# A change to a kernel

A Trainium2 kernel in raw Bass. Each change is traced through the code before it is run; then its result is given, and at the end why.

## The inputs

From the reference program:

~~~python
D_MODEL = 2048
BATCH = 1
SEQ = 256
DEPTH = 2
GRID_W = 64
CTX_LEN = 256
HD = 64
H_A = 8
D_A = H_A * HD
H_B = 12
HKV_B = 4
D_B = H_B * HD
KV_B = HKV_B * HD
H_C = 6
NOPE_C = 128
ROPE_DIM = 64
QK_C = NOPE_C + ROPE_DIM
V_C = 128
D_C = H_C * V_C
Q_LORA = 768
KV_LORA = 512
D_MIX = D_A + D_B + D_C
N_IN = 3 * D_A + D_B + 2 * KV_B + Q_LORA + KV_LORA + ROPE_DIM + D_MIX
NA_ROWS = 8
NA_COLS = 16
SW_WINDOW = 128
SW_BLOCK = 128
Q_BLOCK = 128
ROPE_BASE = 10000.0
ADA_SCALE = 0.5
EPS = 1e-6
NEG_INF = -1e30
DEPTH_2 = 1
MEM_LEN = 256
SG_CHUNK = 128
SG_GROUPS = 8
SG_WIDTH = D_MODEL // 2
SG_GROUP_DIM = SG_WIDTH // SG_GROUPS
GLA_HEADS = 4
GLA_DK = D_MODEL // 2
GLA_DV = D_MODEL
GLA_HEAD_K = GLA_DK // GLA_HEADS
GLA_HEAD_V = GLA_DV // GLA_HEADS
GLA_GATE_RANK = 16
GLA_TAU = 16.0
GLA_CHUNK = 64
GLA_LOG_DECAY_MIN = -1.0
XA_HEADS = 4
XA_HEAD_DIM = 128
XA_WIDTH = XA_HEADS * XA_HEAD_DIM
D_FF = 5632
CONV_WIDTH = 3
_drawn_inputs = setup_inputs
def setup_inputs(seed=0):
    out = dict(first_inputs(seed))
    for name, value in second_inputs(seed + 1).items():
        if name != "x":
            out[name + "_2"] = value
    return out
def setup_inputs(seed=0):
    import zlib
    import numpy as np
    out = dict(_drawn_inputs(seed))
    spreads = {}
    factors = {'norm_w': 8.0,
     'b_ada': 8.0,
     'qn_a': 8.0,
     'kn_a': 8.0,
     'rpb_a': 8.0,
     'qn_b': 8.0,
     'kn_b': 8.0,
     'sink_b': 8.0,
     'qa_norm': 8.0,
     'kva_norm': 8.0,
     'w_qb': 2.855,
     'qn_c': 8.0,
     'kn_c': 8.0,
     'sg_ln_b_2': 64.0,
     'ffn_conv_b_2': 31.608,
     'pre_norm_mix_2': 7.51,
     'sg_ln_g_2': 8.0,
     'sg_b_2': 8.0,
     'gla_w_gate2_2': 8.0,
     'gla_b_gate_2': 24.45,
     'gla_norm_g_2': 8.0,
     'post_norm_mix_2': 8.0,
     'pre_norm_xa_2': 8.0,
     'mem_norm_g_2': 8.0,
     'post_norm_xa_2': 8.0,
     'pre_norm_ffn_2': 8.0,
     'post_norm_ffn_2': 8.0}
    for name, (base, spread) in spreads.items():
        noise = np.random.default_rng([zlib.crc32(name.encode()), seed]).standard_normal(out[name].shape)
        drawn = base * np.exp(spread * noise) if base else spread * noise
        out[name] = __import__('jax').numpy.asarray(drawn.astype(out[name].dtype))
    for name, factor in factors.items():
        out[name] = (out[name] * factor).astype(out[name].dtype)
    return out
~~~

## The kernel

This version passes the check below. Parts that the changes do not touch are left out, as marked.

~~~python
from contextlib import ExitStack
import concourse.bass as bass
from concourse import mybir
F32 = mybir.dt.float32
F32R = mybir.dt.float32r
I32 = mybir.dt.int32
ACT = mybir.ActivationFunctionType
ALU = mybir.AluOpType
AX_X = mybir.AxisListType.X
P = 128
D = 2048
KT = D // P
LAYERS = 2
EPS = 1e-6
NB = 512
# ... lines 16 to 18 left out
QK_C = NOPE + ROPE
# ... lines 20 to 51 left out
    def s(self, i, j):
        return self.at[i, j][1]
# ... lines 54 to 64 left out
def build(nc, A, out, xs):
    ds = bass.ds
    ctx = ExitStack()
    with ctx:
# ... lines 69 to 83 left out
        WL = place("w_lo", RAW_SLOTS * SLOT, F32R, offset=raw_off).rearrange("p (s n) -> p s n", s=RAW_SLOTS)
        WH = place("w_hi", SPLIT_SLOTS * SLOT, F32R, offset=hi_off).rearrange("p (s n) -> p s n", s=SPLIT_SLOTS)
# ... lines 86 to 117 left out
        F = place("f_arena", 24832, F32, offset=f_off)
# ... lines 119 to 133 left out
        PTB = F[:, E0 + 5120:E0 + 6144].rearrange("p (b n) -> p b n", b=2)
# ... lines 135 to 149 left out
        CQT = F[:, E0:E0 + 3072].rearrange("p (k n) -> p k n", k=6)
        CKVT = F[:, E0 + 3072:E0 + 5120].rearrange("p (k n) -> p k n", k=4)
        QKC = F[:, E0 + 5120:E0 + 7168].rearrange("p (j n) -> p j n", j=4)
        CS = (U[:, :, 512:1024], U[:, :, CKV:CKV + NB])
        PBC, PTC = U[:, 0:2, 1024:1536], U[:, 2:4, 1024:1536]
# ... lines 155 to 164 left out
        HS = RA.rearrange("p (k x n) -> p k x n", k=KT, x=2)
# ... lines 166 to 168 left out
        PS = ctx.enter_context(nc.psum_tensor("ps", [P, 8, NB], F32))
# ... lines 170 to 184 left out
        pair_used, plain_used, mod_used = sem("pair_used"), sem("plain_used"), sem("mod_used")
        mod_half = sem("mod_half")
        acc_done, acc_free = sem("acc_done"), sem("acc_free")
        def rows(w):
            return w.rearrange("(k p) n -> p k n", p=P)
        PH, seq, kinds = {}, [], []
        count = dict(S=0, P=0, M=0)
        def phase(name, iters, chunks):
            PH[name] = Phase(iters, chunks)
        def put(name, i, j):
            k = PH[name].src[j][0]
            PH[name].at[i, j] = (len(seq), count[k])
            seq.append((PH[name], i, j))
            kinds.append((k, count[k]))
            count[k] += 1
        def blk(kind, w, kts, nch, c0=0, cols=NB, blk0=0):
            wr = rows(w)
            def src(j):
                return lambda i: wr[:, kts * j:kts * (j + 1), ds(c0 + (blk0 + i) * cols, cols)]
            return [(kind, kts, cols, src(j)) for j in range(nch)]
# ... lines 205 to 214 left out
        for k, p in enumerate(PLACES):
            HOSTED.setdefault(p, []).append((8 + k // 8, k % 8))
# ... lines 217 to 229 left out
        class Ada(Phase):
            def __init__(self, l):
                super().__init__(0, blk("M", w_ada[l], 2, 8))
                made = self.src
                self.src = [(k, kts, cols, lambda n, f=f: f(ADAQ[n - 8][1])) for k, kts, cols, f in made]
# ... lines 235 to 249 left out
                        put(f"c{l}", i, j)
                put_block(f"z{l}", b)
            for b in range(4):
                put_block(f"wout{l}", b)
        w2 = A["w_in_2"][0]
        def straight(name, iters, chunks):
            phase(name, iters, chunks)
            for i in range(iters):
                for j in range(len(chunks)):
                    put(name, i, j)
        straight("uv", 4, blk("S", w2, 2, 8))
        straight("ma", 4, blk("S", w2, 2, 8, ZMA) + blk("S", A["w_proj_a_2"][0], 2, 4))
        straight("glr", 1, blk("S", w2, 16, 1, ZGLR, GR))
        straight("qkvo", 12, blk("S", w2, 2, 8, ZQ0))
        straight("mb", 4, blk("S", w2, 2, 8, ZMB) + blk("S", A["w_proj_b_2"][0], 2, 8))
        straight("wo2", 4, blk("S", A["w_out_2"][0], 2, 8))
        straight("xk", 1, blk("S", A["xa_wk_2"][0], 2, 8))
        straight("xv", 1, blk("S", A["xa_wv_2"][0], 2, 8))
        straight("xq", 1, blk("S", A["xa_wq_2"][0], 2, 8))
        w_xo = rows(A["xa_wo_2"][0])
        def xo_src(j, b):
            return lambda i: w_xo[:, 2 * j:2 * j + 2, ds((2 * i + b) * NB, NB)]
        straight("xo", 2, [("S", 2, NB, xo_src(j, b)) for b in range(2) for j in range(2)])
        w_up = rows(A["ffn_w_up_2"][0])
        def up_src(j, b):
            return lambda i: w_up[:, 4 * (j % 4):4 * (j % 4) + 4, ds((2 * i + b) * 256 + j // 4 * FF, 256)]
        straight("up", 11, [("S", 4, 256, up_src(j, b)) for b in range(2) for j in range(8)])
        w_dn = rows(A["ffn_w_down_2"][0])
# ... lines 278 to 289 stand in the diff
        SQ0, sq = [], 0
        for l in range(LAYERS):
            SQ0.append([])
            for b in range(8):
                SQ0[l].append(sq)
                sq += 0 if b == 2 else WT[l][b]
            SQ0[l].append(sq)
        for l in range(LAYERS):
            T = 4 if l == 0 else 2
            acc(f"win{l}", WT[l])
            acc(f"kpe{l}", [1])
            acc(f"z{l}", [T])
            for b in range(1, 4):
                acc(f"c{l}", [4] * 2)
                acc(f"z{l}", [T])
            acc(f"wout{l}", [T] * 4)
        acc("uv", [2] * 4)
        acc("ma", [2] * 8)
        acc("glr", [1])
        for name, n in (("qkvo", 12), ("mb", 8), ("wo2", 4), ("xk", 1), ("xv", 1), ("xq", 1), ("xo", 4)):
            acc(name, [2] * n)
        acc("down", [2] * 4)
# ... lines 312 to 324 stand in the diff
        tr_done, tr_free, split_done = sem("tr_done"), sem("tr_free"), sem("split_done")
        tr_hi = sem("tr_hi")
        TRN, trc = {}, dict(n=0, tr_hi=0, split_done=0)
        def trs(name, n, counter="tr_hi"):
            TRN[name] = (trc["n"], trc.get(counter))
            trc["n"] += n
            if counter:
                trc[counter] += n
        trs("vc", 1, None)
        trs("vec", 1, None)
        for l in range(LAYERS):
            if l == 0:
                trs("h0", KT, "split_done")
                trs("flip0", 8, None)
            else:
                trs("flip1", 8, None)
                trs("h1", KT, "split_done")
            trs(f"kpe{l}", 1, None)
            trs(f"cq{l}", 10, None)
            trs(f"y{l}", KT)
            trs(f"gate{l}", 8 if l == 0 else 4, None)
        trs("h2", KT)
        trs("sgw", 2, None)
        trs("sg", 4, None)
        trs("ya", 8)
        trs("gl", 4, None)
        trs("yb", KT)
        trs("mg", KT)
        trs("mem", KT)
# ... lines 354 to 392 left out
        y_in, mem_in, pn_in, gw_in = sem("ya_ready"), sem("mem_in"), sem("post_gain_in"), sem("gate_w_in")
# ... lines 394 to 404 left out
        NORMS = ["h0", "ua0", "ub0", "uc0", "h1", "ua1", "ub1", "uc1", "h2", "ln", "gla", "mem", "p_mix", "hx", "p_xa", "hf", "p_ffn"]
        NI = {n: k for k, n in enumerate(NORMS)}
        SI = {n: k for k, n in enumerate(n for n in NORMS if n not in ("ua0", "ub0", "ua1", "ub1", "ln"))}
        XI = {n: k for k, n in enumerate(["h0", "h1", "h2", "mem", "hx", "hf"])}
        block = ctx.enter_context(nc.Block())
        X2 = X4[:, 0:2]
        MRG = F[:, 4096:8192].rearrange("p (t n) -> p t n", t=2)
# ... lines 412 to 418 left out
        SGT = F[:, T0 + 2048:T0 + 3072].rearrange("p (t n) -> p t n", t=2)
# ... lines 420 to 438 left out
        MEM = F[:, 14336:18432].rearrange("p (t n) -> p t n", t=2)
# ... lines 440 to 455 left out
        def _(sp):
# ... lines 457 to 464 left out
            for g, (ph, i, j) in enumerate(seq):
                kind, kts, cols, src = ph.src[j]
                if g >= RAW_SLOTS:
                    k, n = kinds[g - RAW_SLOTS]
                    sp.wait_ge({"S": pair_used, "P": plain_used, "M": mod_used}[k], n + 1)
                slot = RAW[:, ph.raw_slot(i, j), 0:kts * cols]
# ... lines 471 to 479 left out
        def _(pool):
# ... lines 481 to 511 left out
                    for hf in range(2):
                        qr = 2 * t2 + hf
                        o = (l * H_A * 15 + 7 - qr) * 31 - 48
                        for h in range(H_A):
                            src = bass.AP(t, o + h * 465, [[1, 64], [31, 4], [1, 64]])
                            dst = BREV[64 * hf:64 * hf + 64, t2, 256 * h:256 * h + 256].rearrange(
                                "p (r k) -> p r k", r=4)
                            pool.dma_start(dst, src).then_inc(brev_in, 16)
            pool.wait_ge(acc_free, AC["win0"][0][0] + 4)
            rpb_rows(0)
            pool.wait_ge(tr_free, TRN["y0"][0] + KT)
            pool.dma_start(X4[:, 0:2], xin).then_inc(x_in, 16)
            pool.dma_start(X4[:, 2:4], cin).then_inc(x_in, 16)
            pool.wait_ge(tr_free, TRN["gate0"][0] + 8)
            rpb_rows(1)
            for b in range(4):
                pool.wait_ge(x_added, 4 * b + 4)
                pool.dma_start(xsv[:, :, NB * b:NB * b + NB], X4[:, 0:2, NB * b:NB * b + NB]).then_inc(x_saved, 16)
            pool.wait_ge(tr_free, TRN["y1"][0] + KT)
            pool.wait_ge(x_saved, 64)
            pool.dma_start(X4[:, 0:2], xsv).then_inc(x_in, 16)
            pool.dma_start(CN[:, C_BLK:C_N], A["consts"][:, C_BLK:C_N]).then_inc(sg_in, 16)
            pool.dma_start(SGG[:, 0:SGW], A["sg_ln_g_2"][0].partition_broadcast(P)).then_inc(sg_in, 16)
            pool.dma_start(SGG[:, SGW:2 * SGW], A["sg_ln_b_2"][0].partition_broadcast(P)).then_inc(sg_in, 16)
            pool.dma_start(SGWR, A["sg_w_2"][0].rearrange("g t s -> t g s")).then_inc(sg_in, 16)
            pool.wait_ge(tr_free, TRN["ya"][0] + 8)
            pool.wait_ge(acc_free, AC["ma"][7][0] + 2)
            pool.dma_start(GWT[0:GR, :], A["gla_w_gate2_2"][0]).then_inc(gw_in, 16)
# ... lines 540 to 547 stand in the diff
            pool.wait_ge(mixed, 1)
            pool.dma_start(PN, A["post_norm_xa_2"][0].partition_broadcast(P)).then_inc(pn_in, 16)
            pool.wait_ge(acc_free, AC["down"][0][0] + 2)
            pool.dma_start(PNF, A["post_norm_ffn_2"][0].partition_broadcast(P)).then_inc(pn_in, 16)
        def act_hi(act, ph, i, j):
            n = ph.src[j][1] * ph.src[j][2]
            act.wait_ge(raw_full[ph.raw_slot(i, j)], ph.raw_full(i, j))
            s = ph.s(i, j)
            if not (s < SPLIT_SLOTS):
                act.wait_ge(pair_used, s - SPLIT_SLOTS + 1)
            nc.scalar.copy(WH[:, ph.s_slot(i, j), 0:n], RAW[:, ph.raw_slot(i, j), 0:n]).then_inc(hi_ready, 1)
        def dve_lo(dve, ph, i, j):
            n = ph.src[j][1] * ph.src[j][2]
            dve.wait_ge(hi_ready, ph.s(i, j) + 1)
            nc.vector.tensor_tensor(WL[:, ph.raw_slot(i, j), 0:n], RAW[:, ph.raw_slot(i, j), 0:n],
                                    WH[:, ph.s_slot(i, j), 0:n].bitcast(F32), ALU.subtract).then_inc(lo_ready, 1)
        def gemm_wait(eng, st, ti, T, ph, i, j):
            if ti < T - 1:
                eng.wait_ge(acc_done, st[1] + ti + 1)
            else:
                eng.wait_ge(pair_used, ph.s(i, j) + 1)
        def win_cols(l, b, t):
            if l == 1 and t >= 2 and b in (4, 5):
                return (256, 512) if b == 4 else (0, 256)
            return (0, NB)
        def pe_part(pe, ph, i, js, c, kts, cols, X, T, st, lo, hi, span=None):
            j = js[c]
            W = (WH[:, ph.s_slot(i, j)], WL[:, ph.raw_slot(i, j)])
            if lo == 0:
                pe.wait_ge(lo_ready, ph.s(i, j) + 1)
            for t in range(lo, hi):
                if c == 0:
                    v = need_free(st, t)
                    if v is not None:
                        pe.wait_ge(acc_free, v)
                a, z = span(t) if span else (0, cols)
                for kk in range(kts):
# ... lines 585 to 591 stand in the diff
            if hi == T:
                mm.then_inc(pair_used, 1)
        def pe_block_part(pe, ph, i, js, c, kts, cols, X, tiles, st):
            pe_part(pe, ph, i, js, c, kts, cols, X, len(tiles), st, 0, len(tiles))
        def pe_block(pe, ph, i, js, kts, cols, X, tiles, st):
            for c in range(len(js)):
                pe_block_part(pe, ph, i, js, c, kts, cols, X, tiles, st)
        def pe_with_sum(pe, name, l, b, c, T):
            ph, st, n = PH[f"{name}{l}"], AC[f"{name}{l}"][b], turned_at(f"{name}{l}", b, c)
            if n is None:
                pe_part(pe, ph, b, S8, c, 2, NB, x1, T, st, 0, T)
            else:
                pe_part(pe, ph, b, S8, c, 2, NB, x1, T, st, 0, T // 2)
                pe_ada_sum(pe, n, ACC[name])
                pe_part(pe, ph, b, S8, c, 2, NB, x1, T, st, T // 2, T)
        def pe_narrow(pe, ph, cols, X, st, lo=0, hi=KT):
            if lo == 0:
                pe.wait_ge(lo_ready, ph.s(0, 0) + 1)
                pe.wait_ge(acc_free, need_free(st, 0))
            W = (WH[:, ph.s_slot(0, 0)], WL[:, ph.raw_slot(0, 0)])
            for k in range(lo, hi):
                for q, (x, w) in enumerate(((0, 0), (0, 1), (1, 0))):
                    act_k = X[x][:, k, :]
                    m = P if cols == ROPE and k < KT - 1 else cols
                    mm = nc.tensor.matmul(PS[0:m, 0, 0:act_k.shape[1]],
                                          W[w][:, k * cols:k * cols + m], act_k,
                                          start=(k == 0 and q == 0), stop=(k == KT - 1 and q == 2),
                                          skip_group_check=(cols == ROPE))
            if hi == KT:
                mm.then_inc(pair_used, 1)
        def pe_ada_mul(pe, W, ci, n):
            if ci == 0 and n:
                pe.wait_ge(ada_row, n)
            for kk in range(2):
                k = 2 * ci + kk
                g = 32 * (k % ADAG)
                mm = nc.tensor.matmul(PS[g:g + 2, 7, :], SCT[:, k, :], W[:, kk * NB:(kk + 1) * NB],
# ... lines 629 to 636 left out
        def pe_ada_sum(pe, n, acc, to=ADAP):
# ... lines 638 to 643 left out
        def dve_ada(dve, n, ci, acc, halves=(0, 1)):
# ... lines 645 to 647 left out
            for kk in halves:
                if kk == 0:
# ... lines 650 to 652 left out
                k = 2 * ci + kk
                for st in range(streams(n)):
                    wk = w[:, kk * NB:(kk + 1) * NB]
# ... lines 656 to 660 left out
                if kk == 0:
# ... lines 662 to 665 left out
        def dve_ada_bias(dve, n, src=ADAP):
# ... lines 667 to 669 left out
            bias = BAT[:, ds(48 * l + 4 * b, 4)].unsqueeze(2).broadcast_to([P, 4, m])
            nc.vector.tensor_tensor(ADA[:, l, ds(4 * b, 4), 0:m], src[:, :, 0:m], bias, ALU.add).then_inc(ada_free, 1)
# ... lines 672 to 721 left out
        def dve_units(dve, L, nb, US, bias, dest, vdim, nsink=None, ahead=None):
# ... lines 723 to 791 left out
        def ab_mods(l):
# ... lines 793 to 795 left out
            for k, step in enumerate(parts):
# ... lines 797 to 799 left out
                for name, b, c, lo, hi in step:
                    if name != "win":
                        continue
                    halves = [(n, ci, kk) for n, ci in hosted(f"win{l}", b, c) for kk in range(2)]
# ... lines 804 to 829 left out
        def c_parts(l):
            T = 4 if l == 0 else 2
            out = [[] for _ in c_steps(l)]
            for name, b, first, last in c_spans(l):
# ... lines 834 to 837 left out
                for k, part in enumerate(parts):
                    out[first + k * (last + 1 - first) // len(parts)].append(part)
            return out
        def c_ends(l):
            ends = {1: -1}
            for step, parts in enumerate(c_parts(l)):
                for name, b, c, _, _ in parts:
# ... lines 845 to 847 left out
        def c_mods(l):
# ... lines 849 to 851 left out
            for k, step in enumerate(parts):
# ... lines 853 to 855 left out
                for name, b, c, lo, hi in step:
                    if name != "z":
                        continue
                    halves = [(n, ci, kk) for n, ci in hosted(f"z{l}", b, c) for kk in range(2)]
# ... lines 860 to 878 left out
        def og_line():
            return [(PH["qkvo"], 8 + i, c) for i in range(GH) for c in range(8)] + [(PH["mb"], 0, c) for c in range(9)]
# ... lines 881 to 884 left out
        def _(pe):
            def group(n, ins):
                two = any(TRN[x][0] <= n < TRN[x][0] + 8 for x in ("flip0", "gate0", "flip1"))
                if n >= 4:
                    pe.wait_ge(tr_free, n - 1 if two else n - 3)
# ... lines 890 to 924 left out
            for l in range(LAYERS):
# ... lines 926 to 951 left out
                def product(u):
# ... lines 953 to 955 left out
                    if units[u][0] == "a":
                        _, i, hh, t = units[u]
# ... lines 958 to 960 left out
                    elif units[u][0] == "c":
                        _, i, t = units[u]
# ... lines 963 to 966 left out
                    else:
                        _, i, j, hh, t = units[u]
# ... lines 969 to 999 left out
                def turn_qa(i):
                    if i == 0:
                        pe.wait_ge(tr_free, TRN["flip0" if l == 0 else "h1"][0] + (8 if l == 0 else KT))
                        pe.wait_ge(ada_free, 10 if l == 0 else 22)
                        pe.wait_ge(acc_free, AC[f"win{l}"][2][0] + WT[l][2])
# ... lines 1005 to 1011 left out
                def turn_qb(i, half):
                    if half == 0:
                        pe.wait_ge(stage_ready, 6 * l + 4 + i + 1)
                        if i == 0:
                            pe.wait_ge(acc_free, AC[f"win{l}"][5][0] + WT[l][5])
# ... lines 1017 to 1022 left out
                def weights(name, b, c, lo, hi):
# ... lines 1024 to 1028 left out
                    elif name == "kt":
                        pe.wait_ge(acc_free, AC[f"kpe{l}"][0][0] + 1)
# ... lines 1031 to 1066 left out
                def c_gemm(i, j):
                    st = AC[f"c{l}"][i]
                    pe.wait_ge(raw_full[ph.raw_slot(i, j)], ph.raw_full(i, j))
                    kts, cols = ph.src[j][1], ph.src[j][2]
                    X, o, kn = (CQT, 0, 6) if j < 2 else (CKVT, QK_C, 4)
                    for t in range(4):
                        if j == 0:
                            pe.wait_ge(acc_free, need_free(st, t))
                        if j < 2 and t >= T:
                            continue
                        for kk in range(kts):
                            k = (j % 2) * kts + kk
                            mm = nc.tensor.matmul(PS[:, t, o:o + cols], X[:, k, t * P:t * P + P],
                                                  RAW[:, ph.raw_slot(i, j), kk * cols:(kk + 1) * cols],
# ... lines 1081 to 1181 left out
            first_block("h2", "uv", MRG)
# ... lines 1183 to 1212 left out
            def qkvo_body(i):
                pe_block(pe, PH["qkvo"], i, S8, 2, NB, hT, range(2), acc_at("qkvo", i))
                if i == 0:
                    pe.wait_ge(acc_free, AC["glr"][0][0] + 1)
# ... lines 1217 to 1227 left out
            def gla_body(i):
                pe.wait_ge(gl_of, 2 * i + 1)
                for t in range(2):
                    la = LOGA[:, t, ds(i * GK, GK)]
# ... lines 1232 to 1245 left out
                for X, b in ((QIN, 7), (KIN, 6)):
                    for d in range(2):
                        for t in range(2):
                            tr = nc.tensor.transpose(PS[:, b, (2 * d + t) * P:(2 * d + t + 1) * P],
                                                     X[:, t, d * P:d * P + P], ident)
# ... lines 1251 to 1291 left out
            pe_block(pe, PH["mb"], 0, S8, 2, NB, hT, range(2), acc_at("mb", 0, 2, 0))
# ... lines 1293 to 1297 left out
            for i in range(3):
                if i:
                    pe_block(pe, PH["mb"], i, S8, 2, NB, hT, range(2), acc_at("mb", i, 2, 0))
                pe_block(pe, PH["mb"], i, P8, 2, NB, yT, range(2), acc_at("mb", i, 2, 1))
            pe_block(pe, PH["mb"], 3, S8, 2, NB, hT, range(2), acc_at("mb", 3, 2, 0))
            pe.wait_ge(acc_free, AC["mb"][5][0] + 2)
            for c in range(8):
                pe_block_part(pe, PH["mb"], 3, P8, c, 2, NB, yT, range(2), acc_at("mb", 3, 2, 1))
                if c < 6:
                    turn_in("mg", 2 * c, MRG)
                    turn_in("mg", 2 * c + 1, MRG)
            for c in range(8):
                pe.wait_ge(tr_free, TRN["mg"][0] + 2 * c + 2)
                pe_block_part(pe, PH["wo2"], 0, S8, c, 2, NB, hT, range(2), AC["wo2"][0])
                if c < 2:
                    if c == 0:
                        pe.wait_ge(acc_free, AC["mb"][7][0] + 2)
                    turn_in("mg", 12 + 2 * c, MRG)
                    turn_in("mg", 13 + 2 * c, MRG)
            pe.wait_ge(act_x, XI["mem"] + 1)
            for c in range(8):
                pe_block_part(pe, PH["wo2"], 1, S8, c, 2, NB, hT, range(2), AC["wo2"][1])
                turn_in("mem", 2 * c, MEM)
                turn_in("mem", 2 * c + 1, MEM)
            for i in range(2, 4):
                pe_block(pe, PH["wo2"], i, S8, 2, NB, hT, range(2), acc_at("wo2", i))
            pe.wait_ge(tr_free, TRN["mem"][0] + KT)
# ... lines 1325 to 1328 left out
            first_block("hx", "xq", MRG)
            pe.wait_ge(acc_free, AC["xq"][0][0] + 2)
# ... lines 1331 to 1353 left out
            pe.wait_ge(acc_free, AC["xo"][3][0] + 2)
# ... lines 1355 to 1359 left out
            def up_body(i):
                for b in range(2):
                    for c in range(8):
                        j = 8 * b + c
                        W = (WH[:, ph.s_slot(i, j)], WL[:, ph.raw_slot(i, j)])
# ... lines 1365 to 1372 left out
                        for f in (2 * (c // 4), 2 * (c // 4) + 1):
                            if c % 4 == 0 and i:
                                pe.wait_ge(up_sum, 8 * i - 8 + 4 * b + f + 1)
                            for kk in range(4):
                                k = 4 * (c % 4) + kk
                                col = kk * 256 + f % 2 * P
                                last = k == KT - 1
                                for x in ((1, 0) if last else (0, 1)):
                                    X, n = (HS[:, k, 0], 256) if x else (HS[:, k], 512)
                                    mm = nc.tensor.matmul(PS[:, 4 * b + f, 0:n], W[x][:, col:col + P], X,
# ... lines 1383 to 1385 left out
                        mm.then_inc(pair_used, 1)
# ... lines 1387 to 1401 left out
        def _(act):
# ... lines 1403 to 1452 left out
            def evac_to(name, ph, j, T, dst, fn=ACT.Copy):
                def evac(b):
                    st = acc_at(name, b)
                    for t in range(T):
                        gemm_wait(act, st, t, T, ph, b, j)
                        nc.scalar.activation(dst(t, b), PS[:, t, :], fn).then_inc(acc_free, 1)
# ... lines 1459 to 1469 left out
            for l in range(LAYERS):
# ... lines 1471 to 1505 left out
                def u_evac(b, tiles=None):
                    for t in tiles or range(WT[l][b]):
# ... lines 1508 to 1517 left out
                        nc.scalar.copy(U[:, t, b * NB + lo:b * NB + hi], PS[:, t, lo:hi]).then_inc(acc_free, 1)
# ... lines 1519 to 1553 left out
                def exps(u):
# ... lines 1555 to 1560 left out
                    if units[u][0] == "b":
                        _, i, j, hh, _ = units[u]
                        ins = nc.scalar.activation(ES[:, u % 2:u % 2 + 1], GB[:, l, ds(256 + 6 * i + 3 * hh + j, 1)],
                                                   ACT.Exp, bias=NM[:, u % 2:u % 2 + 1])
                    ins.then_inc(exp_done, 1)
                def turned(u):
                    w = len(keys(units[u][-1])) * P
                    act.wait_ge(t_done, un + u + 1)
                    pt = PTC if units[u][0] == "c" else PTB
                    nc.scalar.copy(pt[:, u % 2, 0:w], PS[:, 6, 0:w]).then_inc(pt_ready, 1)
# ... lines 1571 to 1589 left out
                def z_evac(b, tiles=None):
                    tmp = TMPZ if b == 0 else TMPC
                    for t in tiles or range(T):
# ... lines 1593 to 1596 left out
                        nc.scalar.activation(tmp[:, a % 2, :], PS[:, t, :], ACT.Silu).then_inc(acc_free, 1)
# ... lines 1598 to 1611 left out
                def weights(name, b, c, lo, hi):
# ... lines 1613 to 1624 left out
                    elif name == "kpe":
                        if hi == KT:
                            act.wait_ge(sq_used, SQ0[l][8])
                            gemm_wait(act, AC[f"kpe{l}"][0], 0, 1, PH[f"kpe{l}"], 0, 0)
                            nc.scalar.copy(KPT, PS[0:ROPE, 0, :]).then_inc(acc_free, 1)
# ... lines 1630 to 1656 left out
                def c_evac(i):
# ... lines 1658 to 1660 left out
                    for t in range(4):
# ... lines 1662 to 1667 left out
                        nc.scalar.copy(cs[:, t, 384:512], PS[:, t, 320:448]).then_inc(acc_free, 1)
                def c_squares_q(i):
                    act.wait_ge(acc_free, AC[f"c{l}"][i][0] + 4)
# ... lines 1671 to 1743 left out
                        act.wait_ge(x_added, 4 * b)
                        for t in range(4):
                            part_squares(X4[:, t, NB * b - NB:NB * b], t, b - 1, JUNKV)
                    if l and b and c == 3:
                        act.wait_ge(x_added, 16 + 2 * b)
                        for t in range(2):
                            part_squares(X4[:, t, NB * b - NB:NB * b], t, b - 1, JUNKW)
            def first_block(name, ph, scale):
                to_hi(name, range(4), lambda k: HT[:, 0, k, :], 256, scale)
                for c in range(6):
                    act_hi(act, ph, 0, c + 2)
                    to_hi(name, range(2 * c + 4, 2 * c + 6), lambda k: HT[:, 0, k, :], 256, scale)
            act_hi(act, PH["uv"], 0, 0)
            act_hi(act, PH["uv"], 0, 1)
            warm_root()
            act.wait_ge(x_added, 16 + 7)
            part_squares(X4[:, 0, 3 * NB:D], 0, 3, JUNKW)
            act.wait_ge(x_added, 16 + 8)
            part_squares(X4[:, 1, 3 * NB:D], 1, 3, JUNKW, ss_ready)
            root("h2", SS[:, 0:2], RINV[:, 0:2])
            act.wait_ge(rinv_ready, NI["h2"] + 1)
            for h in range(2):
                cols = slice(D // 2 * h, D // 2 * h + D // 2)
                nc.scalar.activation(MRG[:, 0, cols], X2[:, 0, cols], ACT.Copy, scale=RINV[:, 0:1]).then_inc(
                    act_x if h else act_half, 1)
            first_block("h2", PH["uv"], lambda k: VT[:, 32 + k:33 + k])
            uv_evac = evac_to("uv", PH["uv"], 7, 2, lambda t, b: ZU[:, t, ds(b * NB, NB)], ACT.Gelu)
# ... lines 1771 to 1776 stand in the diff
            def sig_loop(name, js, skip=0):
                ph = PH[name]
                def body(i):
                    for j in range(9 if skip and i == 0 else 0, js):
                        act_hi(act, ph, i, j)
                        if j == 9 and not (skip and i == 0):
                            sig_evac(name, i)
                for i in range(4):
                    body(i)
            act_hi(act, PH["ma"], 0, 0)
            act_hi(act, PH["ma"], 0, 1)
            uv_evac(3)
            for j in range(2, 4):
                act_hi(act, PH["ma"], 0, j)
            root("ln", SS[:, 0:2], RINV[:, 0:2])
            for j in range(4, 9):
                act_hi(act, PH["ma"], 0, j)
            sig_evac("ma", 0)
            to_hi("ya", range(8), lambda k: YT[:, 0, k, :], 256)
            sig_loop("ma", 12, 1)
            ph = PH["qkvo"]
            cp = evac_to("qkvo", ph, 7, 2, lambda t, b: ZQ[:, t, ds(b * NB, NB)])
            si = evac_to("qkvo", ph, 7, 2, lambda t, b: ZQ[:, t, ds(b * NB, NB)], ACT.Silu)
            def glr():
                act.wait_ge(gl_x, 1)
                gemm_wait(act, AC["glr"][0], 0, 1, PH["glr"], 0, 0)
                nc.scalar.copy(GLRT[0:GR, :], PS[0:GR, 0, 0:256]).then_inc(acc_free, 1)
# ... lines 1804 to 1833 left out
            def gla_body(i):
                act.wait_ge(gl_cum, 2 * i + 1)
                nc.scalar.copy(VST, ZQ[:, :, ds(VO + i * GV, GV)])
# ... lines 1837 to 1847 left out
                                     PS[:, 6, :].rearrange("p (q n) -> p q n", q=4)[:, :, 0:P:64],
                                     ACT.Exp).then_inc(gl_decs, 1)
                split(8 * i + 3)
                split(8 * i + 4)
                for k, (dst, b) in enumerate(((QT, 7), (KT2, 6))):
                    act.wait_ge(gl_tr, 2 * i + k + 1)
                    nc.scalar.copy(dst, PS[:, b, :].rearrange("p (d n) -> p d n", d=2)).then_inc(gl_qt, 1)
                split(8 * i + 5)
                split(8 * i + 6)
                for t in range(2):
                    act.wait_ge(gl_o, 2 * i + t + 1)
                    nc.scalar.activation(JG[t], PS[:, 4 + t, :], ACT.Square, accum_out=SSO[:, t, ds(i, 1)])
                    nc.scalar.copy(ZQ[:, t, ds(VO + i * GV, GV)], PS[:, 4 + t, :]).then_inc(gl_of, 1)
                    if t == 0:
                        split(8 * i + 7)
                        split(8 * i + 8)
                    else:
                        split(8 * i + 9)
                si(8 + i)
            act.wait_ge(gl_a, 1)
            for i in range(GH):
                gla_body(i)
            act.wait_ge(gl_of, 2 * GH + 1)
            nc.scalar.copy(JG[0][:, 0:8], SSO.rearrange("p t h -> p (t h)")).then_inc(ss_ready, 1)
            split(34)
            root("gla", SSO, RIO)
            for q in range(35, 41):
                split(q)
# ... lines 1876 to 1882 stand in the diff
                else:
                    ins.then_inc(ss_ready, 1)
            def mem_scale(t):
                act.wait_ge(rinv_ready, NI["mem"] + 1)
                ins = nc.scalar.activation(MEM[:, t], MEM[:, t], ACT.Copy, scale=RINV[:, t:t + 1])
                if t == 1:
                    ins.then_inc(act_x, 1)
            def turned_mg(k0):
                to_hi("mg", range(k0, k0 + 2), lambda k: HT[:, 0, k, :], 256)
            def turned_mem(k0):
                to_hi("mem", range(k0, k0 + 2), lambda k: YT[:, 0, k, :], 256, lambda k: VT[:, 64 + k:65 + k])
            ph = PH["mb"]
            for i in range(4):
                for j in range(0 if i else 9, 16):
                    act_hi(act, ph, i, j)
                    if i and j == 9:
                        sig_evac("mb", i)
                    if (i, j) in ((1, 10), (1, 13)):
                        mem_square((j - 10) // 3)
                    if (i, j) == (2, 2):
                        root("mem", SS[:, 0:2], RINV[:, 0:2])
                    if (i, j) in ((2, 5), (2, 7)):
                        mem_scale((j - 5) // 2)
                    if i == 3 and j >= 11:
                        turned_mg(2 * (j - 11))
            wo2_evac = evac_to("wo2", PH["wo2"], 7, 2, lambda t, b: Y2[:, t, ds(b * NB, NB)])
            for i in range(4):
                for c in range(8):
# ... lines 1911 to 1927 left out
            for j in range(8):
                act_hi(act, PH["xk"], 0, j)
                if j == 1:
                    wo2_evac(3)
                    act.wait_ge(acc_free, AC["xk"][0][0])
# ... lines 1933 to 1937 left out
            for j in range(8):
# ... lines 1939 to 1946 left out
                if j == 6:
                    act.wait_ge(rinv_ready, NI["hx"] + 1)
                    nc.scalar.activation(MRG[:, 0], X2[:, 0], ACT.Copy, scale=RINV[:, 0:1]).then_inc(act_x, 1)
# ... lines 1950 to 1966 left out
            def evac_y(name, y, i, b, j):
                st, n = acc_at(name, i, 2, b), 2 * i + b
                for t in range(2):
                    gemm_wait(act, st, t, 2, PH[name], i, j)
                    nc.scalar.copy(y[:, t, n * NB:n * NB + NB], PS[:, t, :]).then_inc(acc_free, 1)
            def evac_squares(name, y, i, b):
                st, n = acc_at(name, i, 2, b), 2 * i + b
                cols = slice(n * NB, n * NB + NB)
                act.wait_ge(acc_free, st[0] + 2)
                part_squares(y[:, 0, cols], 0, n, JUNKB)
                part_squares(y[:, 1, cols], 1, n, JUNKB, y_sq if n < 3 else ss_ready)
            def last_squares(name, j):
                st = acc_at(name, 1, 2, 1)
                for t in range(2):
                    gemm_wait(act, st, t, 2, PH[name], 1, j)
                    nc.scalar.activation(JUNKE[:, t], PS[:, t, :], ACT.Square, accum_out=SSP[:, t, 3:4]).then_inc(
                        ss_ready if t else acc_free, 1)
# ... lines 1984 to 2010 left out
            def half(i, b, f):
                if f % 2 == 0:
                    act.wait_ge(up_done, 2 * (2 * i + b) + f // 2 + 1)
                else:
                    act.wait_ge(pair_used, ph.s(i, 8 * b + 4 * (f // 2) + 3) + 1)
                nc.scalar.copy(HID[:, f], PS[:, 4 * b + f, 256:512]).then_inc(up_half, 1)
            def aff(i, b, f):
# ... lines 2018 to 2020 left out
                nc.scalar.activation(CV[:, b, f, :], HID[:, f], ACT.Identity, scale=CVT[:, 2, ds(c, 1)],
                                     bias=CVT[:, 3, ds(c, 1)]).then_inc(up_aff, 1)
# ... lines 2023 to 2025 left out
            def hiact(i, b, q):
                B = 2 * i + b
                act.wait_ge(up_mul, 2 * B + q + 1)
                nc.scalar.copy(AT[:, 0, ds(2 * B + q, 1), :], AF[:, b, q:q + 1, :]).then_inc(up_hi, 1)
# ... lines 2030 to 2064 left out
        def _(dve):
# ... lines 2066 to 2154 left out
            for l in range(LAYERS):
# ... lines 2156 to 2214 left out
                def a_stage(i):
                    for o, n, dst in ((QA, T, STQ), (KA, 4, STK)):
                        h0 = (o // HD) + 2 * i
                        ins = TT(dst[:, 0:n].rearrange("p t (h n) -> p t h n", n=HD),
                                 U[:, 0:n, ds(o + i * 128, 128)].rearrange("p t (h n) -> p t h n", n=HD),
                                 RI[:, 0:n, ds(h0, 2)].unsqueeze(3).broadcast_to([P, n, 2, HD]), ALU.mult)
                    ins.then_inc(stage_ready, 1)
                def b_stage(i):
# ... lines 2223 to 2225 left out
                    for j in range(3):
                        for hh in range(2):
                            h = 6 * i + 3 * hh + j
                            TT(STB[:, j, 0:T, hh * HD:hh * HD + HD], U[:, 0:T, ds(QB + h * HD, HD)],
                               RI[:, 0:T, ds(16 + h, 1)].broadcast_to([P, T, HD]), ALU.mult)
                    TT(STB[:, 3, :, :].rearrange("p t (h n) -> p t h n", n=HD),
                       U[:, :, ds(KB + i * 128, 128)].rearrange("p t (h n) -> p t h n", n=HD),
                       RI[:, :, ds(28 + 2 * i, 2)].unsqueeze(3).broadcast_to([P, 4, 2, HD]),
# ... lines 2234 to 2267 left out
                for q in range(24):
# ... lines 2269 to 2279 left out
                    if b == 2 and c == 3:
                        dve.wait_ge(acc_free, AC[win][1][0] + WT[l][1])
# ... lines 2282 to 2292 left out
                def largest(u):
# ... lines 2294 to 2296 left out
                    if t < 2 and units[u][0] != "c":
                        if units[u][0] == "a":
                            sl = slice(0, 256)
                            ap = BIASA[:, t, ds(2 * units[u][1] + units[u][2], 1), :].rearrange("p h k -> p (h k)")
# ... lines 2301 to 2305 left out
                    if units[u][0] == "b":
                        _, i, j, hh, _ = units[u]
                        L(mx)
                        mx = TT(NM[:, q:q + 1], NM[:, q:q + 1], NSINK[:, ds(6 * i + 3 * hh + j, 1)], ALU.min)
# ... lines 2310 to 2316 left out
                def out_rows(u):
                    if units[u][0] == "a":
                        _, i, hh, t = units[u]
                        col, w = QA + i * 128 + 64 * hh, HD
                    elif units[u][0] == "c":
                        _, i, t = units[u]
                        col, w = CQ + i * NOPE, NOPE
                    else:
                        _, i, j, hh, t = units[u]
# ... lines 2326 to 2329 left out
                def z_evac(b, tiles=None):
                    tmp = TMPZ if b == 0 else TMPC
                    for t in tiles or range(T):
                        a = 16 * l + b * T + t
                        dve.wait_ge(acc_free, AC[f"z{l}"][b][0] + t + 1)
# ... lines 2335 to 2343 left out
                def weights(name, b, c, lo, hi):
                    if name == "win":
                        for n, ci, kk in halves[b, c, lo]:
                            dve_ada(dve, n, ci, ACC["win"], (kk,))
# ... lines 2348 to 2352 left out
                        if (b, c, lo) == (5, 2, 0):
                            dve.wait_ge(acc_free, AC[win][4][0] + WT[l][4])
# ... lines 2355 to 2431 left out
                for step, ((what, x), parts) in enumerate(zip(c_steps(l), c_parts(l))):
# ... lines 2433 to 2442 left out
                    for name, b, c, lo, hi in parts:
                        if name == "z":
                            for n, ci, kk in halves[b, c, lo]:
                                dve_ada(dve, n, ci, ACC["z"], (kk,))
# ... lines 2447 to 2474 left out
                def w_gated(b, t):
                    st = acc_at(f"wout{l}", b)
                    gemm_wait(dve, st, t, T, po, b, 7)
                    TT(GATED[l][:, t, :], PS[:, t, :], GATEB[:, t // 2, ds(b * NB, NB)], ALU.mult).then_inc(acc_free, 1)
                def w_added(b, t):
                    dve.wait_ge(acc_free, AC[f"wout{l}"][b][0] + t + 1)
                    x = X4[:, t, ds(b * NB, NB)]
# ... lines 2482 to 2535 left out
            for h in range(2):
                cols = slice(D // 2 * h, D // 2 * h + D // 2)
                V.tensor_scalar(MRG[:, 1, cols], X2[:, 1, cols], RINV[:, 1:2], None, ALU.mult).then_inc(
# ... lines 2539 to 2550 left out
            dve.wait_ge(acc_free, AC["ma"][0][0])
# ... lines 2552 to 2586 left out
            def merge_loop(name, js, add, done=0):
                ph = PH[name]
                def evac(i):
                    st = acc_at(name, i, 2, 1)
                    for t in range(2):
                        gemm_wait(dve, st, t, 2, ph, i, js - 1)
                        m = MRG[:, t, ds(i * NB, NB)]
                        if add:
                            L(TT(PS[:, t, :], PS[:, t, :], SGT[:, t, :], ALU.mult))
                            TT(m, m, PS[:, t, :], ALU.add).then_inc(acc_free, 1)
                        else:
                            TT(m, PS[:, t, :], SGT[:, t, :], ALU.mult).then_inc(acc_free, 1)
# ... lines 2599 to 2622 left out
            def gla_body(i):
                qs, ks = ZQ[:, :, ds(i * GK, GK)], ZQ[:, :, ds(GH * GK + i * GK, GK)]
# ... lines 2625 to 2653 left out
                rest(8 * i + 7)
                rest(8 * i + 8)
                rest(8 * i + 9)
            for i in range(GH):
                gla_body(i)
            m = NI["gla"]
            dve.wait_ge(ss_ready, SI["gla"] + 1)
            V.tensor_scalar(SSO, SSO, 1.0 / GV, EPS, ALU.mult, ALU.add).then_inc(ms_ready, 1)
            rest(34)
            dve.wait_ge(rt_ready, m + 1)
            V.reciprocal(RIO, RIO).then_inc(rinv_ready, 1)
            dve.wait_ge(rinv_ready, m + 1)
            dve.wait_ge(gw_in, 48)
            for t in range(2):
                for h in range(GH):
                    o = ZQ[:, t, VO + h * GV:VO + h * GV + GV]
                    ins = V.scalar_tensor_tensor(o, o, RIO[:, t, h:h + 1], GNB, ALU.mult, ALU.mult)
                    if h % 2:
                        rest(35 + 2 * t + h // 2)
            L(ins)
            dve.wait_ge(acc_free, AC["qkvo"][11][0] + 2)
            og = ZQ[:, :, OGO:OGO + D]
            TT(og, og, ZQ[:, :, VO:VO + D], ALU.mult).then_inc(gl_of, 1)
            rest(39)
            rest(40)
            split("yb", range(KT), lambda x, k: YT[:, x, k, :], 256)
            def mb_evac(i):
# ... lines 2681 to 2689 stand in the diff
                split("mem", range(k0, k0 + 2), lambda x, k: YT[:, x, k, :], 256, lambda k: VT[:, 64 + k:65 + k])
            for i in range(4):
                for j in range(0 if i else 9, 16):
                    dve_lo(dve, PH["mb"], i, j)
                    if i and j == 1:
                        mb_evac(i - 1)
                    if (i, j) == (2, 1):
                        mean_eps("mem", 2, D)
                    if (i, j) == (2, 4):
                        mean_rinv("mem", 2)
                    if i == 3 and j >= 11:
                        split_mg(2 * (j - 11))
            for i in range(4):
                for c in range(8):
                    dve_lo(dve, PH["wo2"], i, c)
                    if (i, c) == (0, 1):
                        mb_evac(3)
                    if (i, c) in ((0, 0), (0, 2), (0, 3)):
                        split_mg(10 + 2 * max(c - 1, 0))
                    if i == 1 and c >= 3:
                        split_mem(2 * (c - 3))
                    if i == 2 and c < 3:
                        split_mem(10 + 2 * c)
            def gained(y, gain, n):
                cols = slice(n * NB, n * NB + NB)
                L(TT(y[:, :, cols], y[:, :, cols], bc(gain[:, cols], 2), ALU.mult))
            def post(name, ph, j, y, gain, done):
                st = acc_at(ph, 1, 2, 1)
                dve.wait_ge(acc_free, st[0] + 1)
                L(TT(y[:, 0, 3 * NB:D], PS[:, 0, :], gain[:, 3 * NB:D], ALU.mult))
                mean_parts(name, 2, D)
                TT(y[:, 1, 3 * NB:D], PS[:, 1, :], gain[:, 3 * NB:D], ALU.mult).then_inc(acc_free, 1)
                mean_rinv(name, 2)
                dve.wait_ge(acc_free, st[0] + 2)
# ... lines 2724 to 2739 left out
            for j in range(8):
# ... lines 2741 to 2747 left out
                if j == 6:
                    V.tensor_scalar(MRG[:, 1], X2[:, 1], RINV[:, 1:2], None, ALU.mult).then_inc(dve_x, 1)
# ... lines 2750 to 2779 left out
            def conv(i, b, f):
# ... lines 2781 to 2784 left out
                L(V.scalar_tensor_tensor(cv[:, 1:256], hid[:, 0:255], CVT[:, 1, ds(c, 1)], cv[:, 1:256], ALU.mult, ALU.add))
                V.scalar_tensor_tensor(cv[:, 2:256], hid[:, 0:254], CVT[:, 0, ds(c, 1)], cv[:, 2:256], ALU.mult,
# ... lines 2787 to 2792 left out
            def loact(i, b, q):
                B = 2 * i + b
                dve.wait_ge(up_hi, 2 * B + q + 1)
                TT(AT[:, 1, ds(2 * B + q, 1), :], AF[:, b, q:q + 1, :], AT[:, 0, ds(2 * B + q, 1), :].bitcast(F32),
# ... lines 2797 to 2823 left out
_INS = ['x', 'c', 'ctx', 'c_ctx', 'norm_w', 'w_ada', 'b_ada', 'w_in', 'qn_a', 'kn_a', 'rpb_a', 'qn_b', 'kn_b', 'sink_b',
        'qa_norm', 'kva_norm', 'w_qb', 'w_kvb', 'qn_c', 'kn_c', 'w_out', 'mem_2', 'pre_norm_mix_2', 'w_in_2',
# ... lines 2826 to 2871 left out
~~~

## The check

Each version is built for the chip and then run in the instruction-level simulator with its race detector on. The run must end, and the outputs must be finite and agree with the reference within bounds. A version can fail by a data race, a semaphore race, a deadlock, NaN or inf, wrong values, a read of memory that it has not written, or a refusal by the build. The simulator fills memory that was never written with NaN and refuses most reads of bytes that still belong to an earlier tile.

## Change 1, to the kernel above

~~~diff
--- before.py
+++ after.py
@@ -278,12 +278,14 @@
         def dn_src(j, b):
             return lambda i: w_dn[:, 2 * j:2 * j + 2, ds((2 * i + b) * NB, NB)]
         straight("down", 2, [("S", 2, NB, dn_src(j, b)) for b in range(2) for j in range(22)])
-        AC, seen = {}, dict(f=0, d=0, prev=(0, 0))
+        AC, seen = {}, dict(f=0, d=0, prev=(0, 0), older=(0, 0))
         def acc(name, blocks):
             AC.setdefault(name, [])
             for t in blocks:
-                AC[name].append((seen["f"], seen["d"], seen["prev"]))
-                seen["prev"] = (seen["f"], t)
+                two = name == "mb"
+                k = len(AC[name])
+                AC[name].append((seen["f"], seen["d"], seen["older"] if two and k else seen["prev"], 2 * (k % 2) if two else 0))
+                seen["older"], seen["prev"] = seen["prev"], (seen["f"], t)
                 seen["f"] += t
                 seen["d"] += t - 1
         WT = ([4] * 8, [2, 4, 4, 2, 4, 4, 2, 4])
@@ -312,13 +314,13 @@
         def acc_at(name, b, per=1, sub=0):
             if isinstance(b, int):
                 return AC[name][b * per + sub]
-            f1, d1, p1 = AC[name][per + sub]
-            f2, d2, p2 = AC[name][2 * per + sub] if 2 * per + sub < len(AC[name]) else (None,) * 3
-            f0, d0, _ = AC[name][sub]
+            f1, d1, p1, _ = AC[name][per + sub]
+            f2, d2, p2, _ = AC[name][2 * per + sub] if 2 * per + sub < len(AC[name]) else (None,) * 4
+            f0, d0, _, _ = AC[name][sub]
             df, dd = f1 - f0, d1 - d0
             return (b * df + f0, b * dd + d0, (b * df + (p1[0] - df), p1[1]))
         def need_free(st, ti):
-            f, _, (pf, pt) = st
+            f, _, (pf, pt), _ = st
             if isinstance(pf, int) and pf + pt == 0:
                 return None
             return pf + min(ti + 1, pt)
@@ -540,8 +542,12 @@
             pool.dma_start(GWT[GR:GR + 1, :], A["gla_b_gate_2"]).then_inc(gw_in, 16)
             pool.dma_start(GNB, A["gla_norm_g_2"][0].partition_broadcast(P)).then_inc(gw_in, 16)
             pool.wait_ge(tr_free, TRN["yb"][0] + KT)
+            mem = A["mem_2"].rearrange("a (t p) n -> p (a t) n", p=P)
+            for t in range(2):
+                pool.dma_start(MEM[:, t], mem[:, t]).then_inc(mem_in, 16)
+                pool.wait_ge(pair_used, PH["mb"].s(0, 11 + 3 * t) + 1)
             pool.dma_start(PN, A["post_norm_mix_2"][0].partition_broadcast(P)).then_inc(pn_in, 16)
-            pool.dma_start(MEM, A["mem_2"].rearrange("a (t p) n -> p (a t) n", p=P)).then_inc(mem_in, 16)
+            pool.wait_ge(pair_used, PH["mb"].s(1, 1) + 1)
             for w in range(4):
                 src = A["ffn_conv_w_2"][0, w] if w < 3 else A["ffn_conv_b_2"][0]
                 pool.dma_start(VRC[0:2 * FT, w, :], r128(src)).then_inc(conv_in, 16)
@@ -585,7 +591,7 @@
                     k = c * kts + kk
                     for q, (x, w) in enumerate(((0, 0), (0, 1), (1, 0))):
                         mm = nc.tensor.matmul(
-                            PS[:, t, a:z], X(x, k, t), W[w][:, kk * cols + a:kk * cols + z],
+                            PS[:, st[3] + t, a:z], X(x, k, t), W[w][:, kk * cols + a:kk * cols + z],
                             start=(k == 0 and q == 0), stop=(c == len(js) - 1 and kk == kts - 1 and q == 2))
                 if c == len(js) - 1 and t < T - 1:
                     mm.then_inc(acc_done, 1)
@@ -1771,6 +1777,8 @@
             hi_loop(PH["uv"], S8, uv_evac, last=False, first=1)
             def sig_evac(name, i):
                 st = acc_at(name, i, 2, 0)
+                if name == "mb" and i:
+                    act.wait_ge(acc_free, st[0])
                 for t in range(2):
                     gemm_wait(act, st, t, 2, PH[name], i, 7)
                     nc.scalar.activation(SGT[:, t, :], PS[:, t, :], ACT.Sigmoid).then_inc(acc_free, 1)
@@ -1876,7 +1884,7 @@
             sig_evac("mb", 0)
             to_hi("yb", range(KT), lambda k: YT[:, 0, k, :], 256)
             def mem_square(t):
-                act.wait_ge(mem_in, 16)
+                act.wait_ge(mem_in, 32)
                 ins = nc.scalar.activation(JUNK2, MEM[:, t], ACT.Square, accum_out=SS[:, t:t + 1])
                 if t == 0:
                     L(ins)
@@ -2681,9 +2689,9 @@
                 st = acc_at("mb", i, 2, 1)
                 for t in range(2):
                     gemm_wait(dve, st, t, 2, PH["mb"], i, 15)
-                    m = MRG[:, t, ds(i * NB, NB)]
-                    L(TT(PS[:, t, :], PS[:, t, :], SGT[:, t, :], ALU.mult))
-                    TT(m, m, PS[:, t, :], ALU.add).then_inc(acc_free, 1)
+                    m, o = MRG[:, t, ds(i * NB, NB)], PS[:, st[3] + t, :]
+                    L(TT(o, o, SGT[:, t, :], ALU.mult))
+                    TT(m, m, o, ALU.add).then_inc(acc_free, 1)
             def split_mg(k0):
                 split("mg", range(k0, k0 + 2), lambda x, k: HT[:, x, k, :], 256)
             def split_mem(k0):
~~~

### Trace

1. Hunks in order.
- `AC, seen`: entries become 4-tuples (first free count, done count, predecessor, bank offset). For `"mb"` the offset is `2 * (k % 2)` and the predecessor is `older` when k > 0.
- `acc_at`, `need_free`: unpack four fields. The symbolic return of `acc_at` keeps three.
- Pool queue: MEM is loaded as two DMAs ahead of PN. Waits on `pair_used` stand between them and before the conv loads.
- `pe_part`: output bank becomes `st[3] + t`.
- `sig_evac`: for `"mb"` with i > 0, a wait on `acc_free >= st[0]`.
- `mem_square`: waits for `mem_in` 32 instead of 16.
- `mb_evac`: reads and writes `PS[:, st[3] + t, :]`.

2. Does every user of a tuple get four fields? `pe_part` indexes `st[3]`, and the symbolic branch of `acc_at` would give only three. `Phase.s` reads `self.at[i, j]`, a table keyed by the Python ints of `put`, and `pe_part` calls `ph.s(i, j)` with the same i. The printed loops (`for i in range(3)`, `for i in range(GH)`) are Python loops. So `isinstance(b, int)` holds, and `AC[name][...]` returns four fields. `pe_narrow` and `c_gemm` call `need_free(st, t)` with AC entries. Closed for the printed callers.

3. Values for mb. Let f be the first count of mb[0] and q = f - 2 that of qkvo[11].
- mb[0]: predecessor (q,2), banks 0,1.
- mb[1]: at that moment `older` is (q,2), banks 2,3.
- mb[2]: `older` is mb[0] = (f,2), banks 0,1, first count f+4.
- mb[3]: `older` is mb[1] = (f+2,2), banks 2,3.
- mb[7]: predecessor mb[5] = (f+10,2), banks 2,3.
- wo2[0]: not `"mb"`, so predecessor mb[7], banks 0,1.
Each block from mb[2] on therefore waits for the last user of its own bank pair, and wo2[0] waits for everything.

4. Do the banks match at the readers? Even blocks are read by `sig_evac` as `PS[:, t, :]`, offset 0. Odd blocks are read by `mb_evac` as `PS[:, st[3] + t, :]`, banks 2,3. `merge_loop` for `"ma"` reads `PS[:, t, :]`, with offset 0 there. The in-place `TT(o, o, SGT...)` writes fp32 to PSUM with one PSUM input, which the Trainium skill's PSUM page permits for VectorE; `TT(m, m, o)` also has only one. Closed.

5. What else uses banks 2,3 near mb[1]? The visible GLA uses are banks 4 to 7, and the lines left out may use 2 and 3. mb[1] multiplies `yT`, made by `split("yb")` and `to_hi("yb")`, after the `og` product that follows all `gla_body` calls on DVE; on ACT the `yb` copies follow its `gla_body` calls too. Later `lo_ready` and `hi_ready` values carry both queues. Thus any GLA reader of those banks is ahead of the first write of mb[1]. The transposes of `mg` run beside mb blocks 6 and 7; their bank line is left out, but `n - 3` rotates four banks, and the four-tile GEMMs of layer 0 occupy banks 0 to 3. No printed line places a transpose in 2 or 3.

6. Formerly PE's wait for the immediate predecessor ordered DVE behind the sigmoid. Now mb[2i+1] can start while the sigmoid of mb[2i] is unfinished. Can `mb_evac(i)` read SGT early, or raise `acc_free` out of turn? Its only wait is `gemm_wait`: `acc_done` for t = 0, `pair_used` for pair (i,15) for t = 1. Both come in chunk 15 of P8, after PE's `lo_ready` wait for (i,15). That increment follows `dve_lo(i,15)`, which waits for `hi_ready` from `act_hi(i,15)`. On ACT, `sig_evac("mb", i)` is issued at j = 9, six copies before j = 15; for i = 0 it precedes the whole `range(9, 16)`. The PSUM page states that the ScalarE queue is strict FIFO, and the `hi_ready` count rises on completion of a later ACT instruction. So SGT and both sigmoid increments precede DVE's evacuation. Closed by `act_hi` (i,10..15) standing after `sig_evac`.

7. The other direction: does `sig_evac(i)` overwrite SGT while `mb_evac(i-1)` reads it? The added `act.wait_ge(acc_free, st[0])` asks for i = 1: f+4, which is mb[0] two, mb[1] two. The second increment of mb[1] is on `TT(m, m, o)`, after the SGT product under `L`. For i = 3: f+12, all of mb[0..5]. So increments alternate ACT, DVE, ACT, DVE in a fixed order, and every count keeps one meaning. PE's wait for mb[2], f+1 and f+2, can only be met by the two sigmoids of mb[0]; for mb[3], f+3 and f+4, only by `mb_evac(0)`.

8. Does the new ACT wait deadlock? At i = 1, the added ACT wait stands after `act_hi(1,9)` and asks that `mb_evac(0)` has ended. DVE issues that after `dve_lo(1,1)`, needing only hi copies ACT has already made. `mb_evac(0)` needs pair (0,15), which ACT and DVE fed before. PE then needs mb[2] free (sigmoid of block 0, done). Copying (1,9) may wait on PE for earlier pairs; their lo halves come from DVE right after `mb_evac(0)`. For i = 3 the same: `mb_evac(2)` is at (3,1), and PE's `AC["mb"][5][0] + 2` wait before the last P8 needs just that. No cycle. `mb_evac(3)` at wo2 (0,1) stands where it did, and wo2[0] still waits for mb[7].

9. MEM loads. `mem` is [128,2,2048]; each `mem[:, t]` is [128,2048], equal to `MEM[:, t]`. The guard `tr_free` for yb still stands in front. The second DMA waits for pair (0,11), PN for (0,14), conv for (1,1). ACT first needs `mem_in` 32 in `mem_square(0)` at (1,10), after it has made all copies for (0,11). PE reaches (0,11) without MEM, so no cycle. The DMA page warns that an intermediate count says nothing about one of two DMAs in flight; 32 is the full sum, and `mem_square(1)` waits for 32 as well. Other `mem_in` waiters, if any, are in omitted lines; the printed DVE uses go through `ss_ready` and `rinv_ready`.

10. PN and conv loads moved later. PN's wait (0,14) and conv's (1,1) are passed in the mb phase, before PE's wo2, and the next Pool wait is `mixed`. `pn_in` keeps its order of increments: PN mix first, then the others. Moving these DMAs later adds no conflict with earlier readers, and nothing in the printed mb phase consumes them.

11. Bank conflicts while overlapping: PE in 2,3 with ACT on 0,1; PE in 0,1 with DVE on 2,3. Reuse is guarded per tile by `pf + min(ti + 1, pt)`, as step 3 shows. `start` flags clear one bank's bits each, so an open group in banks 0,1 is untouched.

12. Forecast: no fault was found. The riskiest new access is DVE's read of SGT in `mb_evac`, which lost its PE-mediated wait; it is closed by `act_hi(act, ph, i, j)` for j = 10 to 15 after `sig_evac`. The remaining doubt lies in omitted lines about tuple unpacking, transposition banks and `mem_in` waiters. A pass is expected.

Verdict before the run: it passes the check (chance of passing: 85 in 100).

### Result

The version passed the check. It also gave the right result on a Trainium2 chip.

## Why change 1 passed

A near version failed with a semaphore race:

~~~text
SemaphoreRace: Activation (I-24055) waits for semaphore $171 mem_in >= 16, which can be met by Pool (I-2344) (incremented it to 16) and also by Pool (I-2346) (incremented it to 32): on hardware the wait may pass after either.
~~~

From that version to this one:

~~~diff
--- before.py
+++ after.py
@@ -1885,5 +1885,5 @@
             to_hi("yb", range(KT), lambda k: YT[:, 0, k, :], 256)
             def mem_square(t):
-                act.wait_ge(mem_in, 16 * (t + 1))
+                act.wait_ge(mem_in, 32)
                 ins = nc.scalar.activation(JUNK2, MEM[:, t], ACT.Square, accum_out=SS[:, t:t + 1])
                 if t == 0:
~~~

The place that could most easily break is the split MEM load. Before the change one DMA raised `mem_in` by 16, and the wait for 16 was its full sum. Now the Pool queue issues two DMAs of 16 each on the one semaphore. The `pair_used` wait between them tells nothing about whether the first has landed: it orders issue, not completion.

The near version waited for `16 * (t + 1)`, so `mem_square(0)` waited for 16. The message says that `mem_in >= 16` "can be met by Pool (I-2344)" and "also by Pool (I-2346)". Likely these are the two MEM loads. The passing line `act.wait_ge(mem_in, 32)` needs both increments, so both halves of MEM have landed before either is squared. The rule stands in the message, and the Trainium skill's DMA page agrees: two DMAs in flight that share a semaphore can meet an intermediate count between them.

The bank rotation holds too. The offset `2 * (k % 2)` gives mb[2] the bank pair of mb[0], the `older` predecessor makes it wait for that block, and `act.wait_ge(acc_free, st[0])` keeps the sigmoid from overwriting SGT before `mb_evac` has read it. Those lines stand in the passing version; no run shows it without them.

The trace in hindsight. The forecast was right. Step 9 decided the near version's point: 32 is the full sum of two DMAs of 16, and an intermediate count proves nothing about one of them. Steps 3, 6 and 7 close the bank and SGT risks; recounted, mb[2] starts at f+4, the sigmoid of block 6 waits for f+12, and six copies follow `sig_evac`. One detail of step 5 is off: PE issues the `mg` transposes among the chunks of mb[7] and wo2[0], after the matmuls of block 6; the argument about banks 2 and 3 is unchanged. Step 5 rested on left-out lines for transposition banks and any GLA use of banks 2 and 3, and step 9 left other `mem_in` waiters open; the simulator pass settles these for the check, and the chip run gave the right result.

To carry over. When one DMA is split into two on the same semaphore, check that every wait asks for the sum of both increments, unless the second increment is ordered after the wait or after the first DMA's increment; a compute-progress wait between the two issues does not by itself order their completions.
